# A change to a kernel

A Trainium2 kernel in Tile. Each change is traced through the code before it is run; then its result is given, and at the end why.

## The inputs

From the reference program:

~~~python
D_MODEL = 2048
BATCH = 1
SEQ = 256
DEPTH = 1
DIFF_HEADS = 8
DIFF_D = 64
NSA_HEADS = 8
NSA_KV = 2
NSA_GROUP = NSA_HEADS // NSA_KV
NSA_DK = 128
NSA_DV = 128
CMP_LEN = 32
CMP_STRIDE = 16
CMP_HIDDEN = 256
SLC_LEN = 64
SLC_TOPK = 16
WINDOW = 512
N_BUCKETS = 32
MAX_DISTANCE = 128
D_FF = 5632
CONV_W = 3
Q_BLOCK = 128
EPS = 1e-6
NEG = -1e30
FORCE = 1e30
TINY = 1e-30
DIFF_QK = DIFF_HEADS * 2 * DIFF_D
DIFF_V = DIFF_HEADS * 2 * DIFF_D
NSA_Q = NSA_HEADS * NSA_DK
NSA_K = NSA_KV * NSA_DK
NSA_V = NSA_KV * NSA_DV
N_GATES = NSA_HEADS * 3
SPLIT_SIZES = (DIFF_QK, DIFF_QK, DIFF_V, NSA_Q, NSA_K, NSA_V, NSA_K, NSA_V, NSA_K, NSA_V, N_GATES)
IN_COLS = 2 * DIFF_QK + DIFF_V + NSA_Q + 3 * (NSA_K + NSA_V) + N_GATES
MIX_WIDTH = DIFF_HEADS * 2 * DIFF_D + NSA_HEADS * NSA_DV
ATTN_WIDTH = D_MODEL // 2
HEAD_DIM = 64
N_Q_HEADS = ATTN_WIDTH // HEAD_DIM
N_KV_HEADS = 2
GROUP = N_Q_HEADS // N_KV_HEADS
KV_WIDTH = N_KV_HEADS * HEAD_DIM
WINDOW_2 = 128
BLOCK = 128
def setup_inputs(seed=0):
    out = dict(first_inputs(seed))
    for name, value in second_inputs(seed + 1).items():
        if name != "x":
            out[name + "_2"] = value
    return out
def setup_inputs(seed=0):
    import zlib
    import numpy as np
    out = dict(_drawn_inputs(seed))
    spreads = {}
    factors = {'lambda_q2': 8.0,
     'cmp_pos_k': 8.0,
     'conv_b': 5.884,
     'rnn_lb_logits_2': 8.0,
     'rnn_norm_gain_2': 3.908}
    for name, (base, spread) in spreads.items():
        noise = np.random.default_rng([zlib.crc32(name.encode()), seed]).standard_normal(out[name].shape)
        drawn = base * np.exp(spread * noise) if base else spread * noise
        out[name] = __import__('jax').numpy.asarray(drawn.astype(out[name].dtype))
    for name, factor in factors.items():
        out[name] = (out[name] * factor).astype(out[name].dtype)
    return out
~~~

## The kernel

This version passes the check below. Parts that the changes do not touch are left out, as marked.

~~~python
import math
from collections import deque
from contextlib import ExitStack
import numpy as np
import concourse.bass as bass
import concourse.tile as tile
from concourse import mybir
from concourse._compat import with_exitstack
from concourse.masks import make_identity
F32 = mybir.dt.float32
F32R = mybir.dt.float32r
U8 = mybir.dt.uint8
AF = mybir.ActivationFunctionType
ALU = mybir.AluOpType
AX = mybir.AxisListType
PSUM = bass.MemoryType.PSUM
P = 128
S = 256
D = 2048
KT = D // P
D_FF = 5632
D_FF2 = 8192
NEG = -1e30
# ... lines 24 to 29 stand in the diff
    ("pre_mix", 16), ("pre_ffn", 16), ("mix_pre2", 16), ("mlp_pre2", 16), ("subln", 1),
    ("conv_w", 3 * 88), ("conv_b", 88), ("attn_gain", 8), ("lb", 16), ("rnn_gain", 1),
    ("pos_k", 32), ("pos_v", 32),
):
# ... lines 34 to 37 left out
LEVELS = (64, 32, 16, 8, 4, 2, 1)
@with_exitstack
def tile_two_blocks(ctx, tc, x, xt, w_in, w_out, w_up, w_down, w1k, w2k, w1v, w2v, w_in2, w_out2, w_up2, w_down2,
                    cvec, lamv, tline, post1, post2, post3, post4, sinks, cmask, dist, hmask, vmask, out, dbg=None):
    nc = tc.nc
    V, A, G, T = nc.vector, nc.scalar, nc.gpsimd, nc.tensor
    def dump(name, ap):
        if dbg is not None and name in dbg:
            nc.gpsimd.dma_start(dbg[name], ap)
    con = ctx.enter_context(tc.tile_pool(name="con", bufs=1))
    big = ctx.enter_context(tc.tile_pool(name="big", bufs=1))
    wp = ctx.enter_context(tc.tile_pool(name="wp", bufs=3))
    sm = ctx.enter_context(tc.tile_pool(name="sm", bufs=4))
    acc = ctx.enter_context(tc.tile_pool(name="acc", bufs=4, space=PSUM))
    att = ctx.enter_context(tc.tile_pool(name="att", bufs=4, space=PSUM))
# ... lines 53 to 64 stand in the diff
    def psum_acc():
# ... lines 66 to 71 stand in the diff
        side.extend(steps)
        credit[1] = len(side) / over
    def pump():
        credit[0] = min(credit[0] + credit[1], 4.0)
        while side and credit[0] >= 1.0:
            credit[0] -= 1.0
            side.popleft()()
    def flush():
        while side:
            side.popleft()()
    def skewed(items):
        n = max(len(i) for i in items)
        out = []
        for i in range(len(items) + n - 1):
            for st in range(n):
                j = i - st
                if 0 <= j < len(items) and st < len(items[j]):
# ... lines 89 to 95 stand in the diff
        i0 = 0
        while i0 < len(ks):
            n = 1
            while n < gmax and i0 + n < len(ks) and ks[i0 + n] == ks[i0] + n:
                n += 1
            raw = wp.tile([P, 4 * WMAX], F32, name="raw", tag="raw")
# ... lines 102 to 116 stand in the diff
                    ahead.popleft()()
                kp = {"wh": (wp, "wh"), "wl": (wp, "wl")} if keep is None else {"wh": keep, "wl": keep}
                h, l = [kp[n_][0].tile([P, 2 * WMAX], F32R, name=n_, tag=kp[n_][1]) for n_ in ("wh", "wl")]
                r = raw[:, i * nco:(i + m) * nco]
                A.copy(h[:, :m * nco], r)
                V.tensor_tensor(l[:, :m * nco], r, h[:, :m * nco].bitcast(F32), op=ALU.subtract)
                for j in range(m):
                    yield i0 + i + j, h[:, j * nco:(j + 1) * nco], l[:, j * nco:(j + 1) * nco]
                    if main:
                        pump()
            i0 += n
    def mm_b(ps, xh, xl, kt, h, l, ntile, first, last):
        for j in range(ntile):
# ... lines 130 to 132 left out
            e = last and (j % 2 == 1 or j == ntile - 1)
            T.matmul(o, hj, xh[:, kt, :], start=f, stop=False, skip_group_check=True)
            T.matmul(o, hj, xl[:, kt, :], start=False, stop=False, skip_group_check=True)
            T.matmul(o, lj, xh[:, kt, :], start=False, stop=e, skip_group_check=True)
    def mm_a(ps, ht, lt, h, l, first, last):
        T.matmul(ps, ht, h, start=first, stop=False)
        T.matmul(ps, lt, h, start=False, stop=False)
# ... lines 140 to 152 stand in the diff
        for i, h, l in stream(w, [r[0] for r in rows], c0, nco):
            for t in range(2):
# ... lines 155 to 164 stand in the diff
                    parts = kept[c0] = []
                    for i, h, l in stream(w, [r[0] for r in rows], c0, nco, keep=keep):
                        parts.append((h, l))
                        mm_a(ps, rows[i][1][:, tok(t)], rows[i][2][:, tok(t)], h, l, i == 0, i == n - 1)
                else:
                    for i, (h, l) in enumerate(kept[c0]):
                        mm_a(ps, rows[i][1][:, tok(t)], rows[i][2][:, tok(t)], h, l, i == 0, i == n - 1)
                evac(t, ps, c0, nco)
    def rstd_into(r, ss, n):
        V.tensor_scalar(r, ss, 1.0 / n, EPS, op0=ALU.mult, op1=ALU.add)
        G.tensor_tensor(r, r, nhalf[:, :r.shape[1]], op=ALU.pow)
    def rstd_of(ss, n, width):
# ... lines 177 to 186 stand in the diff
        ss = sm.tile([P, 8], F32, name="ss", tag="ss")
        r = sm.tile([P, 2], F32, name="rc", tag="rc", bufs=2)
        rb = big.tile([P, S], F32, name="rb", tag="rb")
        def chunk(c):
            def f():
                if post is None:
                    for kt in (c * 2, c * 2 + 1):
                        split_evac(xh[:, kt, :], xl[:, kt, :], first[kt // 4][:, kt % 4, :], col(gain, kt))
                else:
                    ys, ry = post
                    for t in range(2):
                        xc = xs[:, t, c * S:(c + 1) * S]
                        V.scalar_tensor_tensor(xc, ys[c // 2][:, t, (c % 2) * S:(c % 2 + 1) * S], ry[t], xc,
                                               op0=ALU.mult, op1=ALU.add)
                    ps = psum_att()
                    for t in range(2):
                        for i in range(2):
                            kt = c * 2 + i
                            T.transpose(ps[:, i * S + t * P:i * S + (t + 1) * P], xs[:, t, kt * P:(kt + 1) * P], ident)
                    for i in range(2):
                        kt = c * 2 + i
# ... lines 208 to 216 stand in the diff
            for t in range(2):
                A.activation(junk[:, :512], xs[:, t, c * 512:(c + 1) * 512], AF.Square, accum_out=ss[:, t * 4 + c:t * 4 + c + 1])
        def rms():
            s2 = sm.tile([P, 2], F32, name="s2", tag="s2")
            V.tensor_reduce(s2, ss.rearrange("p (t c) -> p t c", t=2), axis=AX.X, op=ALU.add)
            rstd_into(r, s2, D)
            ps = psum_att()
            for t in range(2):
                d = sm.tile([P, P], F32, name="rd", tag="rd", bufs=2)
                V.tensor_scalar(d, ones[:, :P], r[:, t:t + 1], None, op0=ALU.mult)
# ... lines 227 to 232 stand in the diff
    def bc(ap, n):
        return ap.unsqueeze(1).to_broadcast([P, n, S])
    def half(ps):
        return ps.rearrange("p (a s) -> p a s", a=2)
    class OutProj:
        def __init__(self, pool, w, gpost):
            self.pool, self.w, self.ys = pool, w, None
            self.grow = []
            for i in range(2):
# ... lines 242 to 248 stand in the diff
            ys, grow = self.ys, self.grow
            if not last:
                for c in range(4):
                    def evac(t, ps, c=c):
                        if first:
                            A.copy(ys[c][:, t, :], ps)
                        else:
                            V.tensor_tensor(ys[c][:, t, :], ps, ys[c][:, t, :], op=ALU.add)
                    block_a(self.w, rows, c * 512, 512, evac)
# ... lines 258 to 271 stand in the diff
                    V.tensor_reduce(s1, ss[t][:, :len(cuts)], axis=AX.X, op=ALU.add)
                    r.append(rstd_of(s1, D, 1)[:, 0:1])
# ... lines 274 to 280 stand in the diff
    with ExitStack() as c1:
        pb = c1.enter_context(tc.tile_pool(name="pb1", bufs=10))
        pm = c1.enter_context(tc.tile_pool(name="pm1", bufs=1))
        pw = c1.enter_context(tc.tile_pool(name="pw1", bufs=3))
        def b4(name):
            return pb.tile([P, 4, S], F32, name=name, tag="b4")
        xf = [b4("xf") for _ in range(4)]
        def load_xt(k, n):
            for g in range(k // 4, (k + n + 3) // 4):
# ... lines 290 to 328 stand in the diff
            T.matmul(ps[:, P:384], q[:, P:S], k, start=True, stop=True)
        def softmax_parts(ps, nT, mn, s, e, i0):
            for t, (o, n, b0) in enumerate(TILES):
                V.tensor_tensor_reduce(e[:, o:o + n], ps[:, o:o + n], nT[:, b0:b0 + n], 1.0, 3.0e38,
                                       ALU.add, ALU.min, mn[:, i0 + t:i0 + t + 1])
            for t, (o, n, _) in enumerate(TILES):
                A.activation(e[:, o:o + n], e[:, o:o + n], AF.Exp, bias=mn[:, i0 + t:i0 + t + 1], scale=-1.0,
                             accum_out=s[:, i0 + t:i0 + t + 1])
        def transposed(e, name):
            pt = psum_att()
            for j in range(3):
                T.transpose(pt[:, j * P:(j + 1) * P], e[:, j * P:(j + 1) * P], ident)
            eT = pw.tile([P, 384], F32, name=name, tag="eT", bufs=4)
            A.copy(eT, pt[:, :384])
            return eT
        def evac_q(dst, scale_b):
# ... lines 345 to 361 stand in the diff
                st["s"] = sm.tile([P, 4], F32, name="s", tag="s")
                st["e"] = []
                ps2 = [psum_att() for _ in range(2)]
                rows = [slice(64 * m, 64 * m + 64) for m in range(2)]
                for m in range(2):
                    T.matmul(ps2[m][:, 0:P], q[rows[m], j, 0:P], k[rows[m], j, 0:P], start=True, stop=True)
                for m in range(2):
                    T.matmul(ps2[m][:, P:384], q[rows[m], j, P:S], k[rows[m], j, :], start=True, stop=True)
                for m in range(2):
                    e = pw.tile([P, 384], F32, name="e", tag=f"e{m}", bufs=2)
                    softmax_parts(ps2[m], tt[:, j, :], st["mn"], st["s"], e, 2 * m)
                    st["e"].append(e)
            def s1():
# ... lines 375 to 379 left out
                V.scalar_tensor_tensor(cf, s[:, 0:2], nlam, rs[:, 2:4], op0=ALU.mult, op1=ALU.mult)
                for t, (o, n, _) in enumerate(TILES):
                    V.scalar_tensor_tensor(es[0][:, o:o + n], es[1][:, o:o + n], cf[:, t:t + 1], es[0][:, o:o + n],
                                           op0=ALU.mult, op1=ALU.add)
                st["aT"] = transposed(es[0], "aT")
            def s2():
                aT, rs = st["aT"], st["rs"]
                po = psum_att()
                vc = slice(j * P, (j + 1) * P)
# ... lines 389 to 392 left out
                for t in range(2):
                    A.activation(junk[:, :P], po[:, tok(t)], AF.Square, scale=rs[:, t:t + 1], accum_out=so[:, t:t + 1])
                r2 = rstd_of(so, 128, 2)
                on = st["on"] = pw.tile([P, S], F32, name="on", tag="on", bufs=2)
# ... lines 397 to 399 left out
            def s3():
                pt = psum_att()
                for t in range(2):
                    T.transpose(pt[:, tok(t)], st["on"][:, tok(t)], ident)
                split_evac(dh, dl, pt[:, :S], sg8)
            return [s0, s1, s2, s3]
        kcT = pm.tile([P, 32], F32, name="kcT")
        vcb = pm.tile([P, 8, P], F32, name="vcb")
        def compress(i, kv, w1, w2, pos):
            bt = pb.tile([P, 32, 2, 16], F32, name="bt", tag="b4")
            G.memset(bt[:, :, :, 15:16], 0.0)
            for g in range(2):
                src = kv[:, 2 * i + g, :]
                win = bass.AP(tensor=src.tensor, offset=src.offset, ap=[list(src.ap[0]), [1, 32], [16, 15]])
                po_ = cv[:, _CV[pos]:_CV[pos] + 32].unsqueeze(2).to_broadcast([P, 32, 15])
                V.tensor_tensor(bt[:, :, g, 0:15], win, po_, op=ALU.add)
            bh = pb.tile([P, 32, 32], F32R, name="bh", tag="b4")
            bl = pb.tile([P, 32, 32], F32R, name="bl", tag="b4")
            btv = bt.rearrange("p l g c -> p l (g c)")
# ... lines 419 to 434 stand in the diff
            def s0():
                pt = psum_att()
                for j in range(2):
                    T.transpose(pt[:, j * 32:(j + 1) * 32], st["hs"][:, j * P:(j + 1) * P], ident[:32, :32])
                st["hT"] = pm.tile([P, 2, 32], F32, name="hT", tag="hT")
                V.tensor_copy(st["hT"], pt[:, :64].rearrange("p (a b) -> p a b", a=2))
            def s1():
                hT = st["hT"]
                po = psum_att()
                if i == 0:
                    for j in range(2):
                        T.matmul(po[:, :32], w2s[:, j, :], hT[:, j, :], start=j == 0, stop=j == 1)
                    V.tensor_copy(kcT, po[:, :32])
                else:
                    hr = pm.tile([P, 2, 2, 4, 16], F32, name="hr")
                    for j in range(2):
                        V.tensor_copy(hr[:, j], hT[:, j, :].rearrange("p (g c) -> p g c", g=2).unsqueeze(2)
                                      .to_broadcast([P, 2, 4, 16]))
                    hrv = hr.rearrange("p j g h c -> p j (g h c)")
                    for g in range(2):
                        for j in range(2):
# ... lines 456 to 462 stand in the diff
            ps = [psum_acc() for _ in range(3)]
            for i, h, l in stream(w_in, range(KT), c0, nco):
                mm_b(ps[:1], xh, xl, i, h, l, 2, i == 0, i == KT - 1)
                for t in range(2):
                    mm_a(ps[1 + t][:, :nco - 256], xh[:, i, tok(t)], xl[:, i, tok(t)], h[:, 256:], l[:, 256:],
                         i == 0, i == KT - 1)
            V.tensor_tensor(t_[:, 0:2, :], half(ps[0]), bc(rb, 2), op=ALU.mult)
            for t in range(2):
                A.mul(t_[:, 2 + t, :], ps[1 + t][:, :256], rc[:, t:t + 1])
                if nco > 512:
                    A.activation(gt[:, t, :], ps[1 + t][:, 256:280], AF.Sigmoid, scale=rc[:, t:t + 1])
            return t_
        pcT = pm.tile([P, 2, S], F32, name="pcT")
        def cmp_scores(nq, g):
            st = {}
            def s0():
                pc = st["pc"] = pm.tile([P, 2, 4, 16], F32, name="pc", tag="pc", bufs=2)
                ps = psum_att()
# ... lines 481 to 484 left out
                for t in range(2):
                    c = pc[:, t]
                    V.scalar_tensor_tensor(c, ps[:, t * 64:(t + 1) * 64].rearrange("p (h c) -> p h c", h=4), -1.0,
                                           cmn[:, t, :].unsqueeze(1).to_broadcast([P, 4, 16]), op0=ALU.mult, op1=ALU.add)
                c = pc.rearrange("p t h c -> p (t h) c")
                mx = sm.tile([P, 8], F32, name="mx", tag="mx")
                V.tensor_reduce(mx, c, axis=AX.X, op=ALU.max)
                V.tensor_tensor(c, c, mx.unsqueeze(2).to_broadcast([P, 8, 16]), op=ALU.subtract)
                A.activation(c, c, AF.Exp)
            def s1():
# ... lines 495 to 510 left out
        def nsa_head(h, nq, tt, branches):
            g, j = h // 4, h % 4
            st = {"e": [], "pT": []}
            def s0():
                for bi, (kvt, _) in enumerate(branches):
                    mn = sm.tile([P, 2], F32, name="mn", tag="mn")
                    s = sm.tile([P, 2], F32, name="s", tag="s")
                    ps = psum_att()
                    scores(ps, nq[:, j, :], kvt[:, g, :])
                    e = pw.tile([P, 384], F32, name="e", tag=f"e{bi}", bufs=2)
                    softmax_parts(ps, tt[:, j, :], mn, s, e, 0)
                    st["e"].append((e, s))
            def s1():
                for (e, s), (_, b) in zip(st["e"], branches):
# ... lines 525 to 528 left out
                    for t, (o, n, _) in enumerate(TILES):
                        V.tensor_scalar(e[:, o:o + n], e[:, o:o + n], rs[:, t:t + 1], None, op0=ALU.mult)
                    st["pT"].append(transposed(e, "pT"))
            def s2():
                po = psum_att()
                T.matmul(po[:, :S], vcb[:64, h, :], pcT[:64, g, :], start=True, stop=False)
                for i, (pT, (kvt, _)) in enumerate(zip(st["pT"], branches)):
                    v = kvt[:, 2:4, g * P:(g + 1) * P]
                    T.matmul(po[:, :S], v[:, 0, :], pT[:, 0:S], start=False, stop=False)
                    T.matmul(po[:, P:S], v[:, 1, :], pT[:, S:384], start=False, stop=i == 1)
                A.copy(mh[:, 4 + h, :], po[:, :S])
# ... lines 540 to 550 stand in the diff
            nq = b4("nq")
            block_b(w_in, 3072 + g * 512, 512, xh, xl, evac_q(nq, rbn))
            if g == 0:
                flush()
            tt = load_T(8 + 4 * g)
# ... lines 556 to 578 stand in the diff
            ah = pa.tile([P, 4, S], F32R, name="ah", tag="ah")
            al = pa.tile([P, 4, S], F32R, name="al", tag="al")
            A.copy(ah, y)
            V.tensor_tensor(al, y, ah.bitcast(F32), op=ALU.subtract)
            act[g] = (ah, al)
            if len(todo) > 1 and g == todo[0][-1] + 1:
                down(todo.pop(0), False)
        return down(todo[0], True)
    with ExitStack() as c2:
        pf = c2.enter_context(tc.tile_pool(name="pf1", bufs=11))
        pa = c2.enter_context(tc.tile_pool(name="pa1", bufs=5))
        op = OutProj(pf, w_down, post2)
        def up(g):
            ab = []
            for u in range(2):
                y = pf.tile([P, 4, S], F32, name="cy", tag="b4")
                def evac(b, ps):
                    z = pf.tile([P, 2, S], F32, name="z", tag="z", bufs=3)
                    V.tensor_tensor(z, half(ps), bc(rb, 2), op=ALU.mult)
                    for i in range(2):
                        j = 2 * b + i
                        ch = u * 44 + g * 4 + j
                        w = [col("conv_w", q_ * 88 + ch) for q_ in range(3)]
                        A.activation(y[:, j, :], z[:, i, :], AF.Identity, bias=col("conv_b", ch), scale=w[2])
                        for q_ in (1, 0):
                            d = 2 - q_
                            V.scalar_tensor_tensor(y[:, j, d:], z[:, i, :S - d], w[q_], y[:, j, d:],
                                                   op0=ALU.mult, op1=ALU.add)
                block_b(w_up, u * D_FF + g * 512, 512, xh, xl, evac)
# ... lines 608 to 613 left out
        xh, xl, rc, rb = to_xT("mix_pre2", res)
    dump("x2", xs)
    with ExitStack() as c3:
        pb = c3.enter_context(tc.tile_pool(name="pb2", bufs=11))
        pm = c3.enter_context(tc.tile_pool(name="pm2", bufs=1))
        pw = c3.enter_context(tc.tile_pool(name="pw2", bufs=2))
        def b4(name):
            return pb.tile([P, 4, S], F32, name=name, tag="b4")
        mh = pm.tile([P, 12, S], F32R, name="mh")
        ml = pm.tile([P, 12, S], F32R, name="ml")
# ... lines 624 to 648 left out
            def f(b, ps):
                V.tensor_tensor(dst[:, 2 * b:2 * b + 2, :], half(ps), bc(sb, 2), op=ALU.mult)
            return f
        def recur(hf, fl, qr):
# ... lines 653 to 670 left out
                def f():
                    E = st[L] = b4("E")
                    bv, ev = runs(bb, L), runs(E, L)
                    ref = bv[:, :, L - 1:L].to_broadcast([P, 4 * S // (2 * L), L])
                    G.tensor_tensor(ev[:, :, L:], bv[:, :, L:], ref, op=ALU.subtract)
                    G.tensor_tensor(ev[:, :, :L], ref, bv[:, :, :L], op=ALU.subtract)
                    A.activation(E, E, AF.Exp)
                    V.tensor_tensor(ev[:, :, L:], ev[:, :, L:], runs(qr, L)[:, :, L:], op=ALU.mult)
                    V.tensor_tensor(ev[:, :, :L], ev[:, :, :L], runs(ky, L)[:, :, :L], op=ALU.mult)
                return f
            def products(L):
                def f():
                    E = st.pop(L)
                    ps = psum_att()
                    if L == P:
                        for j in range(4):
                            T.matmul(ps[:, j * P:(j + 1) * P], E[:, j, 0:P], E[:, j, P:S], start=True, stop=True)
                        A.copy(at[:, 2], ps.rearrange("p (h s) -> p h s", h=4))
                        return
                    for b in range(2):
                        for j in range(4):
                            eb = E[:, j, b * P:(b + 1) * P]
                            up = eb.rearrange("p (n l) -> p n l", l=2 * L)[:, :, L:]
                            T.matmul(ps[:, (b * 4 + j) * 64:(b * 4 + j + 1) * 64], eb, up, start=True, stop=True)
                    dst = at[:, 0:2].rearrange("p b h s -> p (b h) s")
                    src = ps.rearrange("p (m t) -> p m t", m=8)
                    if L == 64:
                        A.copy(dst[:64, :, 64:], src[:64])
                    else:
                        li = LEVELS.index(L) - 1
                        V.copy_predicated(dst.rearrange("p m (n l) -> p m n l", l=2 * L)[:, :, :, L:],
                                          hm[:, li, :].unsqueeze(1).to_broadcast([P, 8, 64])
                                          .rearrange("p m (n l) -> p m n l", l=L),
                                          src.rearrange("p m (n l) -> p m n l", l=L))
                return f
            def diagonal(b):
                def f():
                    ps = psum_att()
                    for j in range(4):
                        T.matmul(ps[:, tok(j)], ky[:, j, tok(b)], qr[:, j, tok(b)], start=True, stop=True)
                    V.copy_predicated(at[:, b], dg.unsqueeze(1).to_broadcast([P, 4, P]), ps.rearrange("p (h s) -> p h s", h=4))
                return f
            lv = (128,) + LEVELS
            steps = [gates, sums, decays(lv[0]), diagonal(0), diagonal(1)]
# ... lines 715 to 720 left out
        def window_heads(hg, qa, kd, va):
# ... lines 722 to 727 left out
            def head(i):
                h = hg * 4 + i
                d = {}
                def s0():
# ... lines 732 to 734 left out
                    rows = slice(64 * (h % 2), 64 * (h % 2) + 64)
# ... lines 736 to 746 left out
                def s1():
# ... lines 748 to 763 left out
            def end():
                mn, s = st["mn"], st["s"]
                es = sm.tile([P, 8], F32, name="es", tag="es")
                V.tensor_tensor(es.rearrange("p (i t) -> p i t", t=2), mn.rearrange("p (i t) -> p i t", t=2),
                                nsk[:, hg * 4:hg * 4 + 4].unsqueeze(2).to_broadcast([P, 4, 2]), op=ALU.subtract)
                A.activation(es, es, AF.Exp)
                V.tensor_tensor(s, s, es, op=ALU.add)
                V.reciprocal(s, s)
                sv = s.rearrange("p (i t) -> p i t", t=2)
                for t in range(2):
                    V.tensor_tensor(ao[t][:, hg * 256:(hg + 1) * 256].rearrange("p (i d) -> p i d", i=4),
                                    st["ex"].rearrange("p i (t d) -> p i t d", t=2)[:, :, t, :],
                                    sv[:, :, t:t + 1].to_broadcast([P, 4, 64]), op=ALU.mult)
            return [head(i) for i in range(4)]
        def window_out():
            def norm():
                so = sm.tile([P, 2], F32, name="so", tag="so")
                sq = sm.tile([P, 2, 2], F32, name="sq", tag="sq")
# ... lines 782 to 789 left out
                def f():
                    pt = psum_att()
                    for t in range(2):
                        T.transpose(pt[:, tok(t)], ao[t][:, j * P:(j + 1) * P], ident)
                    split_evac(mh[:, j, :], ml[:, j, :], pt[:, :S], col("attn_gain", j))
                return f
            return [norm] + [tr(j) for j in range(8)]
        def recur_out(j, at, iv, gv, dh, dl):
            st = {}
            def s0():
# ... lines 800 to 812 left out
            def s1():
# ... lines 814 to 840 left out
        for g in range(2):
            for m in range(2):
                if g == m:
                    A.copy(kd[64 * m:64 * m + 64, g, :], kvt[64 * m:64 * m + 64, 0, :])
# ... lines 845 to 847 left out
        pt = psum_att()
        for t in range(2):
            T.transpose(pt[:, tok(t)], kvt[:, 1, tok(t)], ident)
        A.copy(va, pt[:, :S].rearrange("p (t c) -> p t c", t=2))
        qa = q_block(0)
        side_add(skewed(window_heads(0, qa, kd, va) + window_heads(1, qa, kd, va)), 46)
        fq = f_and_q(1)
        flush()
        ats[1], steps = recur(1, *fq)
        side_add(steps, 46)
        qa = q_block(1)
        iv = [natural(3328, AF.Copy)]
        side_add(skewed(window_heads(2, qa, kd, va) + window_heads(3, qa, kd, va)) + window_out(), 46)
        iv.append(natural(3328 + 512, AF.Copy))
        gv = [natural(4352, AF.Silu)]
        side_add(skewed([recur_out(j, ats[0], iv[0], gv[0], mh[:, 8 + j, :], ml[:, 8 + j, :]) for j in range(4)]), 16)
        gv.append(natural(4352 + 512, AF.Silu))
        flush()
        m2 = big.tile([P, KT, S], F32R, name="m2", tag="xh")
        op = OutProj(pb, w_out2, post3)
        side_add(skewed([recur_out(j, ats[1], iv[1], gv[1], m2[:, j, :], m2[:, 4 + j, :]) for j in range(4)]), 40)
        op.part(rows_of(0, 12, mh, ml))
        flush()
        dump("mh2", mh.bitcast(F32))
        dump("m22", m2[:, :8].bitcast(F32))
# ... lines 873 to 879 stand in the diff
            y = pf.tile([P, 4, S], F32, name="uy", tag="b4")
            def evac(b, ps):
                V.scalar_tensor_tensor(y[:, 2 * b:2 * b + 2, :], half(ps), 0.0, bc(rb, 2), op0=ALU.max, op1=ALU.mult)
# ... lines 883 to 894 stand in the diff
    large = 16 + (np.log(nf / np.float32(16)) / np.float32(math.log(8.0)) * np.float32(16)).astype(np.int32)
    return np.where(n < 16, n, np.minimum(large, 31))
def _lay_out(inp):
    g = {k: np.ascontiguousarray(v) for k, v in inp.items()}
    f = np.float32
    cols = []
    def add(a):
        cols.append(np.ascontiguousarray(a, dtype=f))
    def tiles(v):
        return v.reshape(-1, P).T
    add(tiles(g["pre_mix_norm"][0]))
    add(tiles(g["pre_ffn_norm"][0]))
    add(tiles(g["mix_pre_gain_2"][0]))
    add(tiles(g["mlp_pre_gain_2"][0]))
    add(tiles(g["diff_subln"][0]))
    for j in range(3):
        add(tiles(g["conv_w"][0, j]))
    add(tiles(g["conv_b"][0]))
    add(tiles(g["attn_out_gain_2"][0]))
    for j in range(2):
        add(tiles(g["rnn_lb_logits_2"][j]))
    add(tiles(g["rnn_norm_gain_2"][0]))
    add(g["cmp_pos_k"][0].T)
    add(g["cmp_pos_v"][0].T)
    cvec = np.concatenate(cols, axis=1)
    lamv = np.stack([g["lambda_q1"][0], g["lambda_q2"][0], g["lambda_k1"][0], g["lambda_k2"][0]]).reshape(1, 256)
    delta = 128 + np.arange(P)[:, None] - np.arange(S)[None]
    tline = np.concatenate([g["rel_bias"], np.full((1, 16), NEG, f)], axis=0)[np.where(delta >= 0, _bucket(delta), 32)].transpose(2, 0, 1)
    q = np.arange(S)
    c = np.arange(16)
    cm = ((16 * c[None] + 31 <= q[:, None]) & (c[None] < 15)).astype(f)
    cmask = cm.reshape(2, P, 16).transpose(1, 0, 2)
# ... lines 927 to 931 left out
    vmask = (np.arange(P)[:, None] // 16 == np.arange(8)[None]).astype(f)
# ... lines 933 to 940 left out
def kernel(**inputs):
# ... lines 942 to 947 left out
    for i, a in enumerate(_lay_out(inputs)):
        arrays[f"in_{i}_dram"] = a
        args.append(nc.dram_tensor(f"in_{i}_dram", a.shape, _mybir.dt.from_np(a.dtype), kind="ExternalInput").ap())
    args.append(nc.dram_tensor("out_0_dram", (S, D), F32, kind="ExternalOutput").ap())
# ... lines 952 to 955 left out
~~~

## The check

Each version is built for the chip and then run in the instruction-level simulator with its race detector on. The run must end, and the outputs must be finite and agree with the reference within bounds. A version can fail by a data race, a semaphore race, a deadlock, NaN or inf, wrong values, a read of memory that it has not written, or a refusal by the build. The simulator fills memory that was never written with NaN and refuses most reads of bytes that still belong to an earlier tile. Tile gives a tile its slot at its first write; tiles of one tag take their slots in the order in which the code first writes them, while other ready work may be reordered; a deadlock over slots is found when the kernel is built.

## Change 1, to the kernel above

~~~diff
--- before.py
+++ after.py
@@ -24,6 +24,10 @@
 TINY = 1e-30
 EPS = 1e-6
 WMAX = 512
+WARM = 8
+NR = 4
+APART = 2
+APART2 = 3
 _CV = {}
 _n = 0
 for _name, _w in (
@@ -53,12 +57,13 @@
     cv = con.tile([P, NCV], F32, name="cv")
     xs = big.tile([P, 2, D], F32, name="xs")
     nc.sync.dma_start(cv[:, :KT], cvec[:, :KT])
+    ones = con.tile([P, S], F32, name="ones")
+    V.memset(ones, 1.0)
     ident = con.tile([P, P], F32, name="ident")
     make_identity(nc, ident)
     nhalf = con.tile([P, 16], F32, name="nhalf")
     G.memset(nhalf, -0.5)
-    ones = con.tile([P, S], F32, name="ones")
-    G.memset(ones, 1.0)
+    junk = con.tile([P, 512], F32, name="junk")
     def col(name, i=0):
         o = _CV[name] + i
         return cv[:, o:o + 1]
@@ -66,6 +71,10 @@
         return acc.tile([P, 512], F32, name="pacc", tag="acc")
     def psum_att():
         return att.tile([P, 512], F32, name="patt", tag="att")
+    A.copy(junk[:, :S], ones)
+    warm = psum_att()
+    for _ in range(WARM):
+        T.matmul(warm[:, :S], ones[:, :P], ones, start=True, stop=True)
     side = deque()
     credit = [0.0, 0.0]
     def side_add(steps, over):
@@ -89,7 +98,7 @@
                     out.append(items[j][st])
         return out
     ahead = deque()
-    early = deque()
+    loads = deque()
     def stream(w, ks, c0, nco, main=True, keep=None):
         gmax = min(8, 4 * WMAX // nco)
         pmax = min(4, 2 * WMAX // nco)
@@ -102,15 +111,12 @@
             rv = raw[:, :n * nco].rearrange("p (k c) -> p k c", k=n)
             r0 = ks[i0] * P
             src = w[r0:r0 + n * P, c0:c0 + nco].rearrange("(k p) c -> p k c", p=P)
-            if len(early) == 5:
-                nc.sync.dma_start(rv[:, :2], src[:, :2])
-                early.popleft()()
-                nc.sync.dma_start(rv[:, 2:], src[:, 2:])
-                early.popleft()()
-            else:
-                nc.sync.dma_start(rv, src)
-            if early:
-                early.popleft()()
+            cut = loads.popleft() if loads else [n]
+            for a in cut:
+                if callable(a):
+                    a()
+                else:
+                    nc.sync.dma_start(rv[:, a[0]:a[1]] if a != n else rv, src[:, a[0]:a[1]] if a != n else src)
             for i in range(0, n, pmax):
                 m = min(pmax, n - i)
                 if main and ahead:
@@ -140,13 +146,19 @@
         T.matmul(ps, ht, l, start=False, stop=last)
     def tok(t):
         return slice(t * P, (t + 1) * P)
-    def block_b(w, c0, nco, xh, xl, evac):
+    def block_b(w, c0, nco, xh, xl, evac, before=None):
         nt = nco // P
         ps = [psum_acc() for _ in range((nt + 1) // 2)]
         for i, h, l in stream(w, range(KT), c0, nco):
             mm_b(ps, xh, xl, i, h, l, nt, i == 0, i == KT - 1)
-        for b, p in enumerate(ps):
-            evac(b, p)
+        def end():
+            for b, p in enumerate(ps):
+                evac(b, p)
+        if before == "wait":
+            return end
+        if before:
+            before()
+        end()
     def block_a(w, rows, c0, nco, evac):
         ps = [psum_acc()[:, :nco] for _ in range(2)]
         n = len(rows)
@@ -155,10 +167,12 @@
                 mm_a(ps[t], rows[i][1][:, tok(t)], rows[i][2][:, tok(t)], h, l, i == 0, i == n - 1)
         for t in range(2):
             evac(t, ps[t])
-    def blocks_apart(w, rows, cuts, evac, keep):
+    def blocks_apart(w, rows, cuts, evac, keep, between=None):
         n = len(rows)
         kept = {}
         for t in range(2):
+            if t == 1 and between:
+                between()
             for c0, nco in cuts:
                 ps = (psum_acc if t == 0 else psum_att)()[:, :nco]
                 if t == 0:
@@ -177,10 +191,17 @@
         r = sm.tile([P, 16], F32, name="rstd", tag="rstd")
         rstd_into(r[:, :width], ss, n)
         return r
-    junk = con.tile([P, 512], F32, name="junk")
     def split_evac(dh, dl, ps, g):
         A.mul(dh, ps, g)
         V.scalar_tensor_tensor(dl, ps, g, dh.bitcast(F32), op0=ALU.mult, op1=ALU.subtract)
+    def load_x(c):
+        cs = slice(c * 512, (c + 1) * 512)
+        nc.sync.dma_start(xs[:, :, cs], x[:, cs].rearrange("(t p) c -> p t c", p=P))
+    def both(*steps):
+        def f():
+            for step in steps:
+                step()
+        return f
     def to_xT(gain, post=None, first=None):
         xh = big.tile([P, KT, S], F32R, name="xh", tag="xh")
         xl = big.tile([P, KT, S], F32R, name="xl", tag="xl")
@@ -208,9 +229,8 @@
                         split_evac(xh[:, kt, :], xl[:, kt, :], ps[:, i * S:(i + 1) * S], col(gain, kt))
                 if c % 2 == 1 and c > 1 and post is not None:
                     squares(c // 2 - 1)
-                if c == 7:
-                    for c_ in range(4) if post is None else (3,):
-                        squares(c_)
+                if c == 7 and post is not None:
+                    squares(3)
                     rms()
             return f
         def squares(c):
@@ -227,6 +247,10 @@
                 T.transpose(ps[:, t * P:(t + 1) * P], d, ident)
             A.copy(rb, ps[:, :S])
         ahead.extend([chunk(c) for c in range(8)])
+        if post is None:
+            ld = [lambda c=c: load_x(c) for c in range(4)]
+            sq = [lambda c=c: squares(c) for c in range(4)]
+            ahead.extend([both(), ld[0], ld[1], ld[2], both(ld[3], sq[0]), sq[1], sq[2], both(sq[3], rms)])
         for _ in range(1 if post is None else 2):
             ahead.popleft()()
         return xh, xl, r, rb
@@ -242,7 +266,7 @@
                 g = pool.tile([P, 1024], F32, name="grow", tag="b4")
                 nc.gpsimd.dma_start(g, gpost[:, i * 1024:(i + 1) * 1024].to_broadcast([P, 1024]))
                 self.grow.append(g)
-        def part(self, rows, last=False, apart=2):
+        def part(self, rows, last=False, done=None):
             first = self.ys is None
             if first:
                 self.ys = [self.pool.tile([P, 2, 512], F32, name="y", tag="b4") for _ in range(4)]
@@ -258,14 +282,15 @@
                 return None
             ss = [sm.tile([P, 8], F32, name="ssy", tag=f"ssy{t}", bufs=2) for t in range(2)]
             r = []
-            done = [0, 0]
+            apart = APART if done is None else APART2
+            n_done = [0, 0]
             cuts = [(0, 512), (512, 512), (1024, 512), (1536, 256), (1792, 256)]
             late = cuts[-apart:]
             def evac(t, ps, c0, n):
                 y = ys[c0 // 512][:, t, c0 % 512:c0 % 512 + n]
                 V.tensor_tensor(y, ps, y, op=ALU.add)
-                i = done[t]
-                done[t] += 1
+                i = n_done[t]
+                n_done[t] += 1
                 A.activation(junk[:, :n], y, AF.Square, accum_out=ss[t][:, i:i + 1])
                 if i == len(cuts) - 1:
                     s1 = sm.tile([P, 1], F32, name="s1", tag="s1")
@@ -274,7 +299,9 @@
                 V.tensor_tensor(y, y, grow[c0 // 1024][:, c0 % 1024:c0 % 1024 + n], op=ALU.mult)
             for c0, n in cuts[:-apart]:
                 block_a(self.w, rows, c0, n, lambda t, ps: evac(t, ps, c0, n))
-            blocks_apart(self.w, rows, late, evac, (self.pool, "b4"))
+            blocks_apart(self.w, rows, late, evac, (self.pool, "b4"), done and (lambda: done(0, ys, r[0])))
+            if done:
+                done(1, ys, r[1])
             return ys, r
     def rows_of(k0, n, h, l, j0=0):
         return [(k0 + i, h[:, j0 + i, :], l[:, j0 + i, :]) for i in range(n)]
@@ -290,39 +317,44 @@
                 a, b = max(k, 4 * g), min(k + n, 4 * g + 4)
                 nc.sync.dma_start(xf[g][:, a - 4 * g:b - 4 * g, :], xt[a * P:b * P, :].rearrange("(k p) s -> p k s", p=P))
         load_xt(0, 2)
-        early.extend([lambda: load_xt(2, 2), lambda: nc.sync.dma_start(cv[:, KT:], cvec[:, KT:]),
-                      lambda: load_xt(4, 4), lambda: load_xt(8, 8),
-                      lambda: nc.sync.dma_start(xs, x.rearrange("(t p) c -> p t c", p=P))])
+        loads.extend([
+            [(0, 1), (1, 2), lambda: load_xt(2, 2), (2, 4)],
+            [lambda: load_xt(4, 4), (0, 4)],
+            [lambda: load_xt(8, 4), (0, 4), lambda: load_xt(12, 4)],
+        ])
         xh, xl, rc, rb = to_xT("pre_mix", first=xf)
         mh = pm.tile([P, 12, S], F32R, name="mh")
         ml = pm.tile([P, 12, S], F32R, name="ml")
         cm = pm.tile([P, 2, 16], F32, name="cm")
-        nc.gpsimd.dma_start(cm, cmask)
         cmn = pm.tile([P, 2, 16], F32, name="cmn")
-        V.tensor_scalar(cmn, cm, -NEG, NEG, op0=ALU.mult, op1=ALU.add)
         vm = pm.tile([P, 8], F32, name="vm")
-        nc.gpsimd.dma_start(vm, vmask)
         rbd = pm.tile([P, S], F32, name="rbd")
         rbn = pm.tile([P, S], F32, name="rbn")
+        def consts():
+            nc.sync.dma_start(cv[:, KT:], cvec[:, KT:])
+            nc.sync.dma_start(cm, cmask)
+            nc.sync.dma_start(vm, vmask)
+            nc.sync.dma_start(lv, lamv.to_broadcast([P, 256]).rearrange("p (a b) -> p a b", a=4))
         def scales():
             V.tensor_scalar(rbd, rb, -0.125, None, op0=ALU.mult)
             V.tensor_scalar(rbn, rb, -(128 ** -0.5), None, op0=ALU.mult)
+        def others():
             V.tensor_scalar(sg8, col("subln"), 0.8, None, op0=ALU.mult)
-        ahead.append(scales)
+            V.tensor_scalar(cmn, cm, -NEG, NEG, op0=ALU.mult, op1=ALU.add)
+            V.tensor_tensor(lp, lv[:, 0:2, :], lv[:, 2:4, :], op=ALU.mult)
+            V.tensor_reduce(ls, lp, axis=AX.X, op=ALU.add)
+            A.activation(ls, ls, AF.Exp)
+            V.scalar_tensor_tensor(nlam, ls[:, 1:2], -0.2, ls[:, 0:1], op0=ALU.add, op1=ALU.subtract)
+        ahead.extend([both(scales, consts), others])
         def load_T(h0):
             t_ = pm.tile([P, 4, S], F32, name="tt", tag="tt", bufs=2)
-            nc.gpsimd.dma_start(t_, tline[h0:h0 + 4].rearrange("h p s -> p h s"))
-            V.tensor_scalar(t_, t_, -1.0, None, op0=ALU.mult)
+            nc.sync.dma_start(t_, tline[h0:h0 + 4].rearrange("h p s -> p h s"))
+            G.tensor_scalar(t_, t_, -1.0, 1.0, op0=ALU.mult, op1=ALU.mult)
             return t_
         lv = pm.tile([P, 4, 64], F32, name="lv")
-        nc.gpsimd.dma_start(lv, lamv.to_broadcast([P, 256]).rearrange("p (a b) -> p a b", a=4))
         lp = pm.tile([P, 2, 64], F32, name="lp")
-        V.tensor_tensor(lp, lv[:, 0:2, :], lv[:, 2:4, :], op=ALU.mult)
         ls = pm.tile([P, 2], F32, name="ls")
-        V.tensor_reduce(ls, lp, axis=AX.X, op=ALU.add)
-        A.activation(ls, ls, AF.Exp)
         nlam = pm.tile([P, 1], F32, name="nlam")
-        V.scalar_tensor_tensor(nlam, ls[:, 1:2], -0.2, ls[:, 0:1], op0=ALU.add, op1=ALU.subtract)
         sg8 = pm.tile([P, 1], F32, name="sg8")
         def scores(ps, q, k):
             T.matmul(ps[:, 0:P], q[:, 0:P], k[:, 0:P], start=True, stop=True)
@@ -345,17 +377,18 @@
             def f(b, ps):
                 V.tensor_tensor(dst[:, 2 * b:2 * b + 2, :], half(ps), bc(scale_b, 2), op=ALU.mult)
             return f
-        def diff_block(i):
+        def diff_block(i, before=None):
             q, k = b4("dq"), b4("dk")
-            block_b(w_in, i * 512, 512, xh, xl, evac_q(q, rbd))
+            block_b(w_in, i * 512, 512, xh, xl, evac_q(q, rbd), before)
+            tt = load_T(4 * i)
             block_b(w_in, 1024 + i * 512, 512, xh, xl, evac_q(k, rb))
             v = pb.tile([P, 2, 512], F32, name="dv", tag="b4")
             def evac(t, ps):
                 A.mul(v[:, t, :], ps, rc[:, t:t + 1])
             block_a(w_in, rows_of(0, KT, xh, xl), 2048 + i * 512, 512, evac)
-            return q, k, v
-        def diff_head(j, qkv, tt, dh, dl):
-            q, k, v = qkv
+            return q, k, v, tt
+        def diff_head(j, qkv, dh, dl):
+            q, k, v, tt = qkv
             st = {}
             def s0():
                 st["mn"] = sm.tile([P, 4], F32, name="mn", tag="mn")
@@ -419,16 +452,17 @@
             A.copy(bh, btv)
             V.tensor_tensor(bl, btv, bh.bitcast(F32), op=ALU.subtract)
             w2s = pm.tile([P, 2, P], F32, name="w2s", tag="w2s", bufs=2)
-            nc.gpsimd.dma_start(w2s, w2.rearrange("(k p) c -> p k c", p=P))
+            nc.sync.dma_start(w2s, w2.rearrange("(k p) c -> p k c", p=P))
             st = {}
-            def rows8(c):
+            def rows(c):
                 def f():
                     if c == 0:
                         st["hid"] = psum_att()[:32, :256]
-                    for i_, h, l in stream(w1, range(8 * c, 8 * c + 8), 0, 256, False):
-                        l_ = 8 * c + i_
+                        st["w"] = stream(w1, range(32), 0, 256, False)
+                    for _ in range(NR):
+                        l_, h, l = next(st["w"])
                         mm_a(st["hid"], bh[:, l_, :], bl[:, l_, :], h, l, l_ == 0, l_ == 31)
-                    if c == 3:
+                    if c == 32 // NR - 1:
                         hs = st["hs"] = pm.tile([32, 256], F32, name="hs", tag="hs")
                         A.activation(hs, st["hid"], AF.Gelu_apprx_tanh)
                 return f
@@ -456,7 +490,7 @@
                             T.matmul(po[:64, tok(g)], hrv[:, j, g * 64:(g + 1) * 64], w2s[:, j, :], start=j == 0, stop=j == 1)
                     for h in range(8):
                         A.mul(vcb[:64, h, :], po[:64, tok(h // 4)], vm[:64, h % 4:h % 4 + 1])
-            return [rows8(c) for c in range(4)] + [s0, s1]
+            return [rows(c) for c in range(32 // NR)] + [s0, s1]
         gt = pm.tile([P, 2, 24], F32, name="gt")
         def kv_block(c0, nco):
             t_ = b4("kv")
@@ -540,11 +574,12 @@
                 V.tensor_tensor(ml[:, 4 + h, :], po[:, :S], mh[:, 4 + h, :].bitcast(F32), op=ALU.subtract)
             return [s0, s1, s2]
         kv = b4("kcvc")
-        block_b(w_in, 4096, 512, xh, xl, evac_q(kv, rb))
-        side_add(compress(0, kv, w1k, w2k, "pos_k") + compress(1, kv, w1v, w2v, "pos_v"), 76)
-        tt = load_T(0)
-        qkv = diff_block(0)
-        side_add(skewed([diff_head(j, qkv, tt, mh[:, j, :], ml[:, j, :]) for j in range(4)]), 44)
+        kv_evac = block_b(w_in, 4096, 512, xh, xl, evac_q(kv, rb), "wait")
+        def kv_done():
+            kv_evac()
+            side_add(compress(0, kv, w1k, w2k, "pos_k") + compress(1, kv, w1v, w2v, "pos_v"), 60)
+        qkv = diff_block(0, kv_done)
+        side_add(skewed([diff_head(j, qkv, mh[:, j, :], ml[:, j, :]) for j in range(4)]), 44)
         kw = kv_block(5120, 536)
         ks = kv_block(4608, 512)
         for g in range(2):
@@ -556,23 +591,22 @@
             side_add(cmp_scores(nq, g) + skewed([nsa_head(4 * g + j, nq, tt, ((kw, 2), (ks, 1))) for j in range(4)]), 60 if g == 0 else 46)
         qkv = diff_block(1)
         flush()
-        tt = load_T(4)
         m2 = big.tile([P, KT, S], F32R, name="m2", tag="xh")
         op = OutProj(pb, w_out, post1)
-        side_add(skewed([diff_head(j, qkv, tt, m2[:, j, :], m2[:, 4 + j, :]) for j in range(4)]), 44)
+        side_add(skewed([diff_head(j, qkv, m2[:, j, :], m2[:, 4 + j, :]) for j in range(4)]), 44)
         op.part(rows_of(0, 4, mh, ml) + rows_of(8, 8, mh, ml, 4))
         flush()
         dump("mh", mh.bitcast(F32))
         dump("m2", m2[:, :8].bitcast(F32))
         xh, xl, rc, rb = to_xT("pre_ffn", op.part(rows_of(4, 4, m2, m2[:, 4:]), True))
     dump("x1", xs)
-    def feed_forward(pool, pa, op, groups, up, parts):
+    def feed_forward(pool, pa, op, groups, up, parts, done=None):
         act = {}
         def down(gs, last):
             rows = []
             for g in gs:
                 rows += rows_of(4 * g, 4, *act.pop(g))
-            return op.part(rows, last)
+            return op.part(rows, last, done if last else None)
         todo = list(parts)
         for g in range(groups):
             y = up(g)
@@ -873,7 +907,7 @@
         xh, xl, rc, rb = to_xT("mlp_pre2", op.part(rows_of(12, 4, m2, m2[:, 4:]), True))
     dump("x3", xs)
     with ExitStack() as c4:
-        pf = c4.enter_context(tc.tile_pool(name="pf2", bufs=11))
+        pf = c4.enter_context(tc.tile_pool(name="pf2", bufs=15))
         pa = c4.enter_context(tc.tile_pool(name="pa2", bufs=5))
         op = OutProj(pf, w_down2, post4)
         def up(g):
@@ -883,12 +917,16 @@
             block_b(w_up2, g * 512, 512, xh, xl, evac)
             A.activation(y, y, AF.Square)
             return y
-        ys, r = feed_forward(pf, pa, op, 16, up, ((0, 1, 2, 3), (4, 5, 6, 7), (8, 9, 10, 11), (12, 13, 14), (15,)))
-        for t in range(2):
+        def done(t, ys, r):
             for c in range(4):
                 xc = xs[:, t, c * 512:(c + 1) * 512]
-                V.scalar_tensor_tensor(xc, ys[c][:, t, :], r[t], xc, op0=ALU.mult, op1=ALU.add)
+                if t == 0:
+                    A.mul(ys[c][:, t, :], ys[c][:, t, :], r)
+                    G.tensor_tensor(xc, ys[c][:, t, :], xc, op=ALU.add)
+                else:
+                    V.scalar_tensor_tensor(xc, ys[c][:, t, :], r, xc, op0=ALU.mult, op1=ALU.add)
                 nc.sync.dma_start(out[tok(t), c * 512:(c + 1) * 512], xc)
+        feed_forward(pf, pa, op, 16, up, ((0, 1, 2, 3), (4, 5, 6, 7), (8, 9, 10, 11), (12, 13, 14), (15,)), done)
 def _bucket(delta):
     n = np.maximum(delta, 0)
     nf = np.maximum(n, 1).astype(np.float32)
~~~

### Trace

1. Hunks in order.
- Constants: WARM 8, NR 4, APART 2, APART2 3.
- Setup: `ones` moves to a Vector memset; `junk` [P,512] is allocated earlier and its first 256 columns are filled by a ScalarE copy; eight warm-up matmuls write one `att` bank.
- `early` becomes `loads`, a list of cuts that `stream` pops once per group.
- `block_b` gains `before` ("wait" or a callable); `blocks_apart` gains `between`.
- `load_x` and `both` are new; `squares`/`rms` for the first norm move out of chunk 7 into later `ahead` entries.
- `part` takes `done`; `apart` becomes 2 or 3.
- First layer: three `loads` entries; constant loads move to `consts`, dependent arithmetic to `others`; `load_T` moves to the sync queue and GpSimd, and into `diff_block`.
- `compress`: one generator advanced four rows per step.
- The kv evacuation is deferred into the next block; `pf2` grows from 11 to 15 bufs; the tail is split per `t` through `done`.

2. Setup. `V.memset(ones, 1.0)` precedes `A.copy(junk[:, :S], ones)` and the matmuls `T.matmul(warm[:, :S], ones[:, :P], ones, start=True, stop=True)`. The operands are written, and the output is 256 fp32 in one bank. Nobody reads `warm`, and its slot returns after the last matmul. Each matmul starts anew, so no stale PSUM bits matter. This place is sound.

3. `loads` syntax. The default is `[n]`: `a != n` is false, so the whole `rv` and `src` move. A tuple never equals an int, so `(0, 4)` slices 0:4. Lambdas are called. For w_in at 4096, `nco` = 512 gives `gmax = min(8, 2048 // 512)` = 4, so 16 row tiles make four groups. The first three groups pop the three entries and the fourth uses `[4]`. Entry 0 covers 0:1, 1:2, 2:4, so all of `raw` is filled.

4. Does each `xf` load precede the chunk that reads it? `load_xt(0, 2)` fills xf[0][:, 0:2]. `load_xt(2, 2)` gives g in range(0, 7 // 4 = 1), columns 2:4 of xf[0]. `load_xt(4, 4)` gives g in range(1, 2), xf[1]. `load_xt(8, 4)` gives xf[2], and `load_xt(12, 4)` gives xf[3]. Every tile is loaded once.

Now the pops. `to_xT` extends `ahead` with chunks 0 to 7, then pops one (`range(1 if post is None else 2)`): chunk 0, kt 0 and 1, which are loaded. In `stream`, `pmax = min(4, 1024 // 512)` = 2, so each group of four makes two trips of `for i in range(0, n, pmax)`, each popping one `ahead` step.

- Group 0: entry 0 runs `load_xt(2, 2)` only. Trip i=0 pops chunk 1: kt 2 and 3, `first[0][:, 2:4]`, loaded. Trip i=2 pops chunk 2: `for kt in (c * 2, c * 2 + 1)` is kt 4 and 5, and `first[kt // 4]` is xf[1], columns 0 and 1.
- xf[1] is loaded only by `[lambda: load_xt(4, 4), (0, 4)]`, entry 1, popped at the start of group 1, after group 0 has yielded all four rows.

So chunk 2 issues `split_evac` on xf[1] before any instruction that writes xf[1] has been traced.

5. Is there some earlier write of xf[1]? The removed code tells what stood there. With `len(early) == 5`, group 0 ran `load_xt(2, 2)`, the `cv` load, and then, by the trailing `if early: early.popleft()()`, `load_xt(4, 4)`. The load for chunk 2 was therefore in group 0, and the new entry 0 has dropped it. `xf = [b4("xf") for _ in range(4)]` only names tiles. The generator has no prefetch: the next group's `raw` and cut come only after the inner `for i` loop ends. Nothing streams between `to_xT` and the kv block. No other line writes xf[1] first.

Group 1 repeats the pattern: trip i=0 pops chunk 3 (xf[1], now loaded), and trip i=2 pops chunk 4: kt 8, xf[2], loaded only by entry 2 in group 2. In group 2, entry 2 loads xf[2] and xf[3], so chunk 5 (kt 10) and chunk 6 (kt 12) are covered. Two chunks thus read unwritten tiles.

6. What does the machine do with it? `A.mul(dh, ps, g)` reads xf[1] with no write behind it, so dependency tracking finds no writer to order it after; the later DMA is only ordered as a write after that read. A tile takes its slot at its first write, so the read either lands on bytes not this tile's, or on memory never written, which holds NaN. Both are a read of memory that has not been written. The builder could complain earlier, because the tile has no slot when its reader comes up; no printed line settles that.

7. Remaining places. Block 1 pops chunks 1 to 7 and `both()`. Block 2 pops `ld[0]`, `ld[1]`, `ld[2]`, ld3+sq0, sq1, sq2, sq3+rms and scales+consts: eight. So `rb`, `rbd` and `cv[:, KT:]` are traced before `before()` runs `kv_evac` and `compress`, and `others` follows on block 3's first trip. `lv` is bound later in the text than `consts`, but before the call. These hold.

Accumulators: two banks wait for kv and two serve dq, which is four of the `acc` bufs. It fits exactly, and the evacuation order is kv first.

8. `compress`: 32 / 4 = 8 steps each, plus two, so 20 steps over 60 trips; one step falls about every three row tiles. A `raw` of eight rows stays half-read for roughly one main group, and `raw` has three bufs. No cycle shows.

9. Tail: with APART2 = 3 the late cuts are 512, 256, 256 wide with four rows. They keep 4 + 2 + 2 = 8 tiles; with four `ys` and two `grow` that is 14 of 15 bufs. `psum_att` supplies three banks of four at t=1. `done(0, ...)` runs after `r[0]` is appended. GpSimd's operands there, as in `load_T`, are all in SBUF. This closes.

10. Weighing. The misplaced `load_xt(4, 4)`, and `load_xt(8, 4)` one group late, are certain on every schedule: the trace order itself puts the read first. Nothing else found comes earlier. The forecast is a failure by reading the `xf` tiles before they are written; a refusal or a slot deadlock at build is the lesser possibility.

Verdict before the run: it reads memory that it has not written, or goes out of bounds (chance of passing: 4 in 100).

### Result

The version read memory that it had not written, or went out of bounds.

~~~text
RuntimeError: Attempt to read data for sbuf tensor xf_106 (id: 13) accessed memory that's uninitialized
~~~

## Trying a fix

Steps 4 and 5 found this: the uninitialized read of `xf_106` (id: 13) fits chunk 2 on `xf[1]`, whose load comes one group late. Chunk 4 on `xf[2]` has the same slip. Each load has to be issued one group earlier, which reordering `loads` alone supplies.

~~~diff
--- before.py
+++ after.py
@@ -319,7 +319,7 @@
         load_xt(0, 2)
         loads.extend([
-            [(0, 1), (1, 2), lambda: load_xt(2, 2), (2, 4)],
-            [lambda: load_xt(4, 4), (0, 4)],
-            [lambda: load_xt(8, 4), (0, 4), lambda: load_xt(12, 4)],
+            [(0, 1), (1, 2), lambda: load_xt(2, 2), (2, 4), lambda: load_xt(4, 4)],
+            [(0, 4), lambda: load_xt(8, 4)],
+            [(0, 4), lambda: load_xt(12, 4)],
         ])
         xh, xl, rc, rb = to_xT("pre_mix", first=xf)
~~~

Group 0 now loads `xf[1]` before chunk 2, group 1 loads `xf[2]` before chunk 4, and group 2 loads `xf[3]` before chunk 6. Every cut still fills its `raw`, and no tile or slot is added. What remains is a fault hidden behind the first. Counts from the printed lines close, so a pass is likely. Chance of passing: 87 in 100.

The patched version passed the check.

The pass confirms that the kernel runs to its end with correct outputs once the three `loads` entries are rearranged; it was not run on a chip. The patch cures the fault: each load is now traced before the chunk that reads it. It leaves the rest of the change in place, but issues the loads of `xf[1]` and `xf[2]` one group earlier than the change had them. Its hunk was the only one, so the run tested it alone.

## Why change 1 failed

The rule for these reads, in the code: what `split_evac` reads of an `xf` tile must be written by an instruction traced before it; the message shows it broken. Each of the first three groups of the first `stream` pops one `loads` entry but two `ahead` chunks, so what both chunks read must have been loaded by that entry, by an earlier one, or by `load_xt(0, 2)` before them.

In the passing kernel `early` protected these lines: it issued `load_xt(4, 4)` in group 0 and `load_xt(8, 8)` in group 1.

A chip would be harmed too (not run): by the code's order nothing makes the read wait for a load traced after it, so `xh` and `xl` would be built from whatever bytes lay there.

The trace in hindsight. Step 4 decided it, pairing each `loads` entry with the two `ahead` pops of its group; step 5 confirmed that no earlier line loads xf[1] and showed where the old `early` queue had done so. The counts in steps 7 to 9 (eight pops, 20 steps over 60, 14 of 15 bufs) also hold.

Step 6 left open whether the builder would refuse first; the result settles that an uninitialized read was reported. Which `xf` it was remains unnamed by index. Beyond the late loads of `xf[1]` and `xf[2]` the trace named no fault, and the patched version's pass showed none.

To carry over. When loads and their consumers are popped from two queues at different rates, list both queues group by group and check that each load is issued before the first consumer that reads its bytes.
